# A change to a kernel

A Trainium2 kernel in raw Bass. Each change is traced through the code before it is run; then its result is given, and at the end why.

## The inputs

From the reference program:

~~~python
D_MODEL = 1024
BATCH = 1
SEQ = 1024
DEPTH = 1
D_FF = 2816
GLA_HEADS = 4
GLA_DK = D_MODEL // 2
GLA_DV = D_MODEL
GLA_HK = GLA_DK // GLA_HEADS
GLA_HV = GLA_DV // GLA_HEADS
GLA_GATE_RANK = 16
GLA_GATE_NORMALIZER = 16.0
GLA_CHUNK = 64
CONV_DIM = D_MODEL
CONV_WIDTH = 31
SPLIT_SIZES = (GLA_DK, GLA_DK, GLA_DV, GLA_GATE_RANK, GLA_DV, 2 * CONV_DIM, 2 * D_MODEL)
SPLIT_POINTS = tuple(int(s) for s in np.cumsum(SPLIT_SIZES)[:-1])
MIX_IN_WIDTH = int(sum(SPLIT_SIZES))
EPS = 1e-6
kernel_name = "hybrid_gla_conformer_conv_macaron"
_drawn_inputs = setup_inputs
def setup_inputs(seed: int = 0) -> dict:
    key = jax.random.key(seed)
    ks = jax.random.split(key, 24)
    f32 = jnp.float32
    L = DEPTH
    def nrm(k, shape, scale):
        return jax.random.normal(k, shape, f32) * scale
    def gain(k, shape):
        return 1.0 + 0.05 * jax.random.normal(k, shape, f32)
    return {
        "x": jax.random.normal(ks[0], (BATCH, SEQ, D_MODEL), f32),
        "ffn1_pre_g": gain(ks[1], (L, D_MODEL)),
        "ffn1_w_in": nrm(ks[2], (L, D_MODEL, 2 * D_FF), D_MODEL ** -0.5),
        "ffn1_w_out": nrm(ks[3], (L, D_FF, D_MODEL), D_FF ** -0.5),
        "ffn1_post_g": gain(ks[4], (L, D_MODEL)),
        "mix_pre_g": gain(ks[5], (L, D_MODEL)),
        "w_mix_in": nrm(ks[6], (L, D_MODEL, MIX_IN_WIDTH), D_MODEL ** -0.5),
        "gla_w_gate_up": nrm(ks[7], (L, GLA_GATE_RANK, GLA_DK), GLA_GATE_RANK ** -0.5),
        "gla_b_gate": nrm(ks[8], (L, GLA_DK), 0.1),
        "gla_norm_g": gain(ks[9], (L, GLA_HV)),
        "gla_w_proj": nrm(ks[10], (L, GLA_DV, D_MODEL), GLA_DV ** -0.5),
        "conv_dw_w": nrm(ks[11], (L, CONV_WIDTH, CONV_DIM), CONV_WIDTH ** -0.5),
        "conv_dw_b": nrm(ks[12], (L, CONV_DIM), 0.02),
        "conv_ln_g": gain(ks[13], (L, CONV_DIM)),
        "conv_ln_b": nrm(ks[14], (L, CONV_DIM), 0.02),
        "conv_w_proj": nrm(ks[15], (L, CONV_DIM, D_MODEL), CONV_DIM ** -0.5),
        "w_mix_out": nrm(ks[16], (L, D_MODEL, D_MODEL), D_MODEL ** -0.5),
        "mix_post_g": gain(ks[17], (L, D_MODEL)),
        "ffn2_pre_g": gain(ks[18], (L, D_MODEL)),
        "ffn2_w_in": nrm(ks[19], (L, D_MODEL, 2 * D_FF), D_MODEL ** -0.5),
        "ffn2_w_out": nrm(ks[20], (L, D_FF, D_MODEL), D_FF ** -0.5),
        "ffn2_post_g": gain(ks[21], (L, D_MODEL)),
    }
def setup_inputs(seed=0):
    import zlib
    import numpy as np
    out = dict(_drawn_inputs(seed))
    spreads = {}
    factors = {'conv_dw_b': 2.878, 'conv_ln_b': 5.617, 'ffn2_post_g': 3.473}
    for name, (base, spread) in spreads.items():
        noise = np.random.default_rng([zlib.crc32(name.encode()), seed]).standard_normal(out[name].shape)
        drawn = base * np.exp(spread * noise) if base else spread * noise
        out[name] = __import__('jax').numpy.asarray(drawn.astype(out[name].dtype))
    for name, factor in factors.items():
        out[name] = (out[name] * factor).astype(out[name].dtype)
    return out
~~~

## The kernel

This version passes the check below. Parts that the changes do not touch are left out, as marked.

~~~python
import concourse.bass as bass
from concourse import mybir
from contextlib import ExitStack
D, SEQ, DFF = 1024, 1024, 2816
HEADS, DK, DV, RANK = 4, 128, 256, 16
TAPS = 31
EPS = 1e-6
P = 128
KT = D // P
TT = SEQ // P
HALF = SEQ // 2
FB = DFF // P
# ... lines 13 to 19 left out
V_FFN1, V_MIX, V_FFN2, V_CB, V_LG, V_LB, V_BG, V_GN = 0, 8, 16, 24, 32, 40, 48, 52
VROWS = 54
S_HEAD = 0
# ... lines 23 to 36 left out
PRODUCTS = {"P1": ("A11", "B11", "X"), "P2": ("A12", "B21", "X"), "P3": ("S4", "B22", "W"), "P4": ("A22", "T4", "X"),
            "P5": ("S1", "T1", "Z"), "P6": ("S2", "T2", "Y"), "P7": ("S3", "T3", "Y")}
ORDER = ("P1", "P6", "P5", "P2", "P7", "P3", "P4")
SLOTS = [PRODUCTS[p][0] for p in ORDER]
# ... lines 41 to 48 left out
TAKES = ("U2", "U4", "C11", "U3", "C22", "C12", "C21")
# ... lines 50 to 52 left out
W_BASE = (0, 7 * FB - 10, 14 * FB - 13)
T_BASE = (0, 7 * FB - 14, 14 * FB - 21)
S_BASE = (0, 4 * FB - 8)
C_BASE = (0, FB - 2)
O_EXTRA = 16
NM = FB // 2
# ... lines 59 to 69 left out
def products_done(n, j, name):
    if isinstance(j, int) and j < 2:
        return P_BASE[n] + FRONT_P[n].index(name) + 1
    return P_BASE[n] + 7 * j - (3 if n else 6) + ORDER.index(name) + 1
def taken_by(n, j, name):
    if isinstance(j, int) and j < 2:
# ... lines 76 to 81 stand in the diff
    return W_BASE[n] + 7 * j - (3 if n else 10) + SLOTS.index(name) + 1
def fills_of(n, form):
    return N_X * n + 4 * (FILLS if n else XT_FILLS).index(form)
def out_step(l):
    return OUT_ORDER[l // NM], l % NM
# ... lines 87 to 97 left out
OT_EARLY = KT - 2
CT_KS = [7, 3, 0, 1, 2, 4, 5, 6]
OUT_KS = [0, 5, 1, 2, 3, 4, 6, 7]
POOL_TILES = (1, 3, 5)
# ... lines 102 to 111 stand in the diff
def build(nc, x, ffn1_w_in, ffn1_w_out, ffn1_post_g, w_mix_in, gla_w_gate_up, gla_w_proj, conv_w_proj,
          w_mix_out, mix_post_g, ffn2_pre_g, ffn2_w_in, ffn2_w_out, ffn2_post_g, xt_c_in, cols_c, taps_c,
          ident_c, masks_c, out):
    F32, FR, U8 = mybir.dt.float32, mybir.dt.float32r, mybir.dt.uint8
# ... lines 116 to 134 left out
    with ctx:
        BASE = -(-nc.sbuf_base // 32) * 32
        def at(name, kb, shape, dt=F32):
            return nc.alloc_sbuf_tensor_at(name, shape, dt, offset=BASE + int(kb * 1024))
        XH = at("XH", 0, [P, KT, SEQ], FR)
        XL = at("XL", 32, [P, KT, SEQ], FR)
        w_raw = at("w_raw", 64, [P, 2, KT, 256])
        w_h = at("w_h", 80, [P, 2, KT, 256], FR)
# ... lines 143 to 149 stand in the diff
        x_row = at("x_row", 168, [P, 2, HALF])
        o_raw = at("o_raw", 176, [P, 2, D])
        o_h = [at(f"o_h{k}", kb, [P, D], FR) for k, kb in enumerate((64, 0, 8, 16, 24, 72, 192.25, 200.25))]
        o_l = [at(f"o_l{k}", kb, [P, D], FR) for k, kb in enumerate((68, 4, 12, 20, 28, 76, 196.25, 108))]
# ... lines 154 to 160 left out
        XF = {f: (at(f"{f}h", kb, [P, 4, HALF], FR), at(f"{f}l", kb + 8, [P, 4, HALF], FR))
              for f, kb in {"B21": 0, "B22": 16, "T3": 32, "T1": 64, "B11": 144, "T2": 160, "T4": 176}.items()}
        XF["B12"] = (at("B12h", 176, [P, 4, HALF], FR), at("B12l", 184, [P, 4, HALF], FR))
        pw = at("pw", 48, [P, 2, 2, KT, P])
        ws = at("ws", 80, [P, 7, 2, 4, P], FR)
        u3 = at("u3", 108, [P, 2, 512])
        s_sum = at("s_sum", 192, [P, 3, 4, P])
        sb1 = at("sb1", 198, [P, 2, 512])
        u2 = at("u2", 128, [P, 2, 512])
        u4 = at("u4", 132, [P, 2, 512])
        hid = at("hid", 136, [P, 2, 2, 512])
        s_buf = at("s_buf", 112, [P, 4, HALF])
        T1 = at("T1_out", 0, [P, NM, HALF])
        T2 = at("T2_out", 22, [P, NM, HALF])
        B12 = at("B12_out", 64, [P, NM, HALF])
# ... lines 176 to 206 left out
        cols = at("cols", 206.75, [P, 64])
# ... lines 208 to 212 left out
        PU = nc.alloc_psum_tensor("PU", [P, 2, 2, 512], F32)
        PG = nc.alloc_psum_tensor("PG", [P, 2, 1024], F32)
        GL, CACC = PG[:, 0, :], PG[:, 1, :]
        BANK = {"X": [PU[:, p, 0, :] for p in range(2)], "Y": [PU[:, p, 1, :] for p in range(2)],
# ... lines 217 to 221 left out
        XB = [PU[:, 0, 0, :], PU[:, 0, 1, :], PU[:, 1, 1, :], PU[:, 1, 0, :]]
        YB = [PG[:, 0, 0:512], PG[:, 0, 512:1024], PG[:, 1, 0:512], PG[:, 1, 512:1024]]
        MIXB = [OUTB[0], OUTB[1], OUTB[3], OUTB[2]]
        def form_source(name, par):
            if name in ("S1", "S2", "S4"):
                return s_sum[:, ("S1", "S2", "S4").index(name), :, :]
            return {"A11": pw[:, par, 0, 0:4, :], "A12": pw[:, par, 0, 4:8, :],
                    "S3": pw[:, par, 1, 0:4, :], "A21": pw[:, par, 1, 0:4, :], "A22": pw[:, par, 1, 4:8, :]}[name]
# ... lines 230 to 240 left out
        gate_full = [sem("gate_full0"), sem("gate_full1")]
        up_full = [sem("up_full0"), sem("up_full1")]
        form_sum, form_hi, form_lo, p_done = sem("form_sum"), sem("form_hi"), sem("form_lo"), sem("p_done")
        p1_taken, taken, gated0, gated1 = sem("p1_taken"), sem("taken"), sem("gated0"), sem("gated1")
        hid_ready, s_part = sem("hid_ready"), sem("s_part")
        e_stored, o_stored, s_stored = sem("e_stored"), sem("o_stored"), sem("s_stored")
        tr_done, x_hi, x_lo, t12_sum, t34_sum = [sem(n) for n in ("tr_done", "x_hi", "x_lo", "t12_sum", "t34_sum")]
# ... lines 248 to 254 left out
        w0_in, w0_ready, xsq, xsq_sum, x_var, x_eps, x_rstd, x_diag, x_rows, row_copied = [sem(n) for n in (
            "w0_in", "w0_ready", "xsq", "xsq_sum", "x_var", "x_eps", "x_rstd", "x_diag", "x_rows", "row_copied")]
        g_scaled, g_half, x_norm, x_t = sem("g_scaled"), sem("g_half"), sem("x_norm"), sem("x_t")
# ... lines 258 to 282 left out
        def _(sp):
# ... lines 284 to 303 left out
            def residual(q, src, t):
                buf = xt_c[q][:, :] if t % 3 == 2 else xt[:, t % 3, :]
                sp.dma_start(buf, src[:, t, :]).then_inc(x_full[t % 3], 16)
            def store_x(q, dst, done, t):
                sp.wait_ge(x_new, 8 * q + t + 1)
                sp.dma_start(dst[:, t, :], FACC[:, t * D:(t + 1) * D]).then_inc(done[t], 16)
            def post_gain(q, g):
                sp.dma_start(gB[q][:, :], g[0, :].partition_broadcast(P)).then_inc(gb_full, 16)
            def pre_gain(g):
# ... lines 313 to 319 stand in the diff
            def up_raw(par, wv, j):
                sp.dma_start(pw[:, par, 1, :, :], wv[:, :, ds(DFF + j * P, P)]).then_inc(up_full[par], 16)
            def pair_raw(n, j, par, wv):
                if n == 0 and isinstance(j, int) and j == 2:
                    sp.wait_ge(p_done, products_done(0, 0, "U01"))
                else:
                    sp.wait_ge(form_lo, forms_done(n, j - 2, "A22"))
                gate_raw(par, wv, j)
                up_raw(par, wv, j)
            def store_even(n, m, src):
                sp.wait_ge(hid_ready, N_H * n + 4 * m + 2)
                sp.dma_start(f_d[ds(m, 1), :, F_A11, :].rearrange("a p t -> p (a t)"), src).then_inc(e_stored, 16)
            def store_odd_front():
                sp.wait_ge(hid_ready, 4)
                for form, src in ((F_A22, sb1[:, 1, :]), (F_A12, u3[:, 1, :])):
                    sp.dma_start(f_d[ds(0, 1), :, form, :].rearrange("a p t -> p (a t)"), src).then_inc(o_stored, 16)
            def store_odd(n, m):
                sp.wait_ge(hid_ready, N_H * n + 4 * m + 4)
                sp.dma_start(f_d[ds(m, 1), :, F_A22:F_A12 + 1, :].rearrange("a p f t -> p (a f t)"),
                             hid[:, 1, :, :].rearrange("p a t -> p (a t)")).then_inc(o_stored, 16)
            def store_sums(n, m):
                sp.wait_ge(s_part, 4 * NM * n + 4 * m + 4)
                sp.dma_start(f_d[ds(m, 1), :, F_S1:F_S4 + 1, :].rearrange("a p f t -> p (a f t)"),
                             s_buf[:, :, :].rearrange("p f t -> p (f t)")).then_inc(s_stored, 16)
            def hidden_phase(n, wv, ov):
                pair_raw(n, 2, 0, wv)
                if n:
                    store_even(n, 0, u3[:, 0, :])
                pair_raw(n, 3, 1, wv)
# ... lines 349 to 355 stand in the diff
                    pair_raw(n, 2 * i + 2, 0, wv)
                    store_even(n, i, hid[:, 0, 1, :])
                    pair_raw(n, 2 * i + 3, 1, wv)
# ... lines 359 to 391 left out
            def out_phase(n, ov, q, gain, src, dst, done):
                for l in range(RAWS, N_L):
# ... lines 394 to 404 left out
                    if l in (66, 68, 70, 72):
                        store_x(q, dst, done, l // 2 - 33)
                        residual(q, src, l // 2 - 30)
                for t in range(4, TT):
                    store_x(q, dst, done, t)
                    if t + 3 < TT:
                        residual(q, src, t + 3)
# ... lines 412 to 419 stand in the diff
            load_xt(0, 4)
            sp.dma_start(ident[:, :], ident_c).then_inc(ident_in, 16)
            for part in range(len(XT_PARTS[1])):
                load_xt(1, part)
# ... lines 424 to 548 left out
        def _(pe):
# ... lines 550 to 569 left out
            def rank_unit(u, half, ready):
                par, tok, cols = S_HEAD % 2, slice(half * HALF, (half + 1) * HALF), slice(0, 2 * RANK)
# ... lines 572 to 643 left out
            def product(n, name, j, par, slot=None, fills=None):
                form, xform, bank = PRODUCTS[name]
                front = isinstance(j, int) and j < 2
                slot = SLOTS.index(slot or form)
                hi, lo = XF[xform]
# ... lines 649 to 669 left out
            def whole(n, half, up):
# ... lines 671 to 676 left out
                for part in range(2):
                    form, xform = (("A11", "A12"), ("A21", "A22"))[up][part], f"B{part + 1}{half + 1}"
                    slot = SLOTS.index("S3" if form == "A21" else form)
                    hi, lo = XF[xform]
# ... lines 681 to 687 left out
            def x_transposes(n, form):
                tile0 = {"B11": 0, "B21": 0, "B12": 4, "B22": 4, "T1": 0, "T2": 4, "T3": 4, "T4": 0}[form]
                f0 = {"B11": 0, "B21": 4, "B12": 0, "B22": 4, "T1": 0, "T2": 4, "T3": 0, "T4": 4}[form]
                ready = {"B11": (xn_ready, 12), "B12": (xn_ready, 16), "T1": (t12_sum, 4),
                         "T2": (t12_sum, 8), "T3": (t34_sum, 4), "T4": (t34_sum, 8)}
                if form in ("B11", "B21"):
                    pe.wait_ge(y_drained, 14 if form == "B11" else 16)
                if form in ready:
                    pe.wait_ge(*ready[form])
                for k in range(4):
                    r = fills_of(n, form) + k
                    if form == "T3" and k == 2:
                        pe.wait_ge(gated1, FB * n + 1)
                    elif form == "T3" and k == 3:
                        pe.wait_ge(hid_ready, N_H * n + 2)
                    elif form != "B11":
                        pe.wait_ge(x_lo, r - 3)
                    for j in range(4):
# ... lines 706 to 722 stand in the diff
                pe.wait_ge(xsq_sum, 7 * half + 7)
                for c in range(4):
                    last = pe.matmul(BANK["YW"[half]][1][:, c:c + 1], s_x[:, half, c * P:(c + 1) * P], ones_m[:, 0:1],
                                     start=True, stop=True)
                last.then_inc(x_var, 1)
            def x_spread(half):
                pe.wait_ge(x_diag, half + 1)
                pe.matmul(BANK["YW"[half]][1], ones_m[:, :], diag_x[:, half, :], start=True, stop=True).then_inc(x_rows, 1)
            def pair_block(up, half, bank):
                if up:
                    pe.wait_ge(hid_ready, half + 1)
                dst = BANK[bank][1]
                for part in range(2):
                    form, slot = FRONT_W0[2 * up + part]
                    xform = f"B{part + 1}{half + 1}"
                    hi, lo = XF[xform]
                    w = SLOTS.index(slot)
                    pe.wait_ge(form_lo, forms_done(0, 1, form))
                    for k in range(4):
                        pe.wait_ge(x_lo, fills_of(0, xform) + k + 1)
                        pe.matmul(dst, ws[:, w, 0, k, :], hi[:, k, :], start=(part + k == 0), stop=False)
                        pe.matmul(dst, ws[:, w, 0, k, :], lo[:, k, :], start=False, stop=False)
                        last = pe.matmul(dst, ws[:, w, 1, k, :], hi[:, k, :], start=False, stop=(part + k == 4))
                last.then_inc(p_done, 1)
            def first_phase():
# ... lines 748 to 757 stand in the diff
                pair_block(1, 1, "W")
                for name in ORDER:
                    product(0, name, 2, 0, None, fills_of(0, PRODUCTS[name][1]))
                for name in ORDER:
# ... lines 762 to 838 left out
            def head(h, first):
# ... lines 840 to 896 left out
                if first:
                    s1 = S_HEAD + 1
# ... lines 899 to 1007 left out
            for i in range(4):
                for half in range(2):
                    ready = {n: (ct_lo, 8 * half + n + 1) for n in range(KT)} if i == 0 else None
# ... lines 1011 to 1015 left out
        def _(act):
            A = act.activation
            def hi(par, full, used, nblk=2):
# ... lines 1019 to 1084 left out
            def form(n, name, j, par, slot=None, freed=None):
                pairs = FB // 2 * n + (j // 2 if isinstance(j, int) else j[0])
                jj = j if isinstance(j, int) else j[1]
                if name in ("A11", "A12"):
                    act.wait_ge(gate_full[par], 16 * (pairs + 1))
                elif name in ("A21", "A22"):
                    act.wait_ge(up_full[par], 16 * (pairs + 1))
                else:
                    act.wait_ge(form_sum, S_BASE[n] + 4 * (jj - 2 + n) + SUMS.index(name) + 1)
                if freed is not None:
                    act.wait_ge(p_done, freed)
                A(ws[:, SLOTS.index(slot or name), 0, :, :], form_source(name, par), ACT.Copy).then_inc(form_hi, 1)
# ... lines 1097 to 1099 left out
            def x_fill(n, form, ks=range(4)):
                if form == "T4":
                    act.wait_ge(p_done, products_done(n, 0, "U01"))
                for k in ks:
                    act.wait_ge(tr_done, 4 * FILLS.index(form) + k + 1)
                    A(XF[form][0][:, k, :], TB[form][k], ACT.Copy).then_inc(x_hi, 1)
            def copy_p1(n, j, par):
                act.wait_ge(p_done, products_done(n, j, "P1"))
                if not isinstance(j, int) or j >= 2:
                    act.wait_ge(hid_ready, N_H * n + 2 * (j - 1))
                A(sb1[:, par, :], BANK["X"][par], ACT.Copy).then_inc(p1_taken, 1)
            def gate0(n, j, par):
                act.wait_ge(taken, taken_by(n, j, "C11"))
                buf = u3 if isinstance(j, int) and j < 2 else sb1
                A(buf[:, par, :], buf[:, par, :], ACT.Silu).then_inc(gated0, 1)
            def gate1(n, j, par):
                act.wait_ge(taken, taken_by(n, j, "C12"))
                A(u4[:, par, :], u4[:, par, :], ACT.Silu).then_inc(gated1, 1)
# ... lines 1118 to 1131 stand in the diff
                following("A12")
                gate0(n, j, par)
                following("S3")
                following("S4")
                gate1(n, j, par)
                following("A22")
            def x_square(half, k):
                act.wait_ge(xt_in[half][xt_part(half, k)], 16)
# ... lines 1140 to 1156 stand in the diff
            def raw_gate(half):
                act.wait_ge(g_scaled, half + 1)
                buf = (sb1, u3)[half][:, 0, :]
                A(buf, buf, ACT.Silu).then_inc((gated0, gated1)[half], 1)
            def pair_gate(half):
                act.wait_ge(p_done, products_done(0, 1, f"G1{half}"))
                A((sb1, u3)[half][:, 1, :], BANK["XZ"[half]][1], ACT.Silu).then_inc((gated0, gated1)[half], 1)
            def form0(i):
                name, slot = FRONT_W0[i]
                form(0, name, 1, 1, slot)
            def first_front():
                act.wait_ge(cols_in, 16)
                for half in range(2):
                    for k in range(KT):
# ... lines 1171 to 1199 stand in the diff
                    form(n, "S2", 2, 0, None, products_done(n, 1, "P6"))
                    form(n, "S1", 2, 0, None, products_done(n, 1, "P5"))
                    form(n, "A12", 2, 0, None, products_done(n, 0, "G01"))
                    form(n, "S3", 2, 0, None, products_done(n, 1, "P7"))
# ... lines 1204 to 1213 stand in the diff
                hidden_pair(n, FB - 1, 1, None, {"S3": lambda: step_hi(n, 0), "A22": lambda: step_hi(n, 1)})
            def set_free(n, l):
                name, m = out_step(l)
                if m < NM - TAIL.get(name, 1):
                    act.wait_ge(step_done, N_FREED * n + whole_steps(l + 1))
                else:
                    act.wait_ge(o_done, N_OUT * n + 4 * (l // NM) + 4)
            def step_hi(n, l):
# ... lines 1222 to 1226 left out
                if l < 2:
                    act.wait_ge(p_done, products_done(n, FB - 1, "P6"))
# ... lines 1229 to 1276 left out
            def s2(t):
# ... lines 1278 to 1297 left out
            def head(h, first, final):
                u0 = U_HEAD + 16 * h
                g0 = G_HEAD + 16 * h
                def ahead(j, nblk=2):
# ... lines 1302 to 1318 left out
                if first:
                    def og_tmp(half, d, muls):
# ... lines 1321 to 1323 left out
                        bank = PU[:, d, 1 - d, :]
# ... lines 1325 to 1480 left out
            def s1(t):
                square1(t, 1, y_drained, 2 * t + 2)
            def s2(t):
# ... lines 1484 to 1497 left out
        def _(dve):
            TT_, STT, TS = dve.tensor_tensor, dve.scalar_tensor_tensor, dve.tensor_scalar
# ... lines 1500 to 1567 left out
            def x_rest(n, form, ks=range(4)):
                for k in ks:
                    dve.wait_ge(x_hi, N_X * n + 4 * FILLS.index(form) + k + 1)
                    hi, lo = XF[form]
                    TT_(lo[:, k, :], TB[form][k], hi[:, k, :], ALU.subtract).then_inc(x_lo, 1)
            def sums(n, j, par, pairs):
                a11, a12, a21, a22 = (form_source(f, par) for f in ("A11", "A12", "S3", "A22"))
                s1, s2, s4 = (form_source(f, par) for f in ("S1", "S2", "S4"))
                done = S_BASE[n] + 4 * (j - 2 + n)
                dve.wait_ge(gate_full[par], 16 * (FB // 2 * n + pairs + 1))
                dve.wait_ge(up_full[par], 16 * (FB // 2 * n + pairs + 1))
                if not isinstance(j, int) or j > 2 or (n and j == 2):
                    dve.wait_ge(form_lo, forms_done(n, j - 1, "S4"))
                elif n:
                    dve.wait_ge(form_lo, W_BASE[n])
                TT_(s1, a21, a22, ALU.add).then_inc(form_sum, 1)
                TT_(a21, a11, a21, ALU.subtract).then_inc(form_sum, 1)
                dve.wait_ge(form_sum, done + 1)
                TT_(s2, s1, a11, ALU.subtract).then_inc(form_sum, 1)
                dve.wait_ge(form_sum, done + 3)
                TT_(s4, a12, s2, ALU.subtract).then_inc(form_sum, 1)
            def done_product(n, j, name):
                dve.wait_ge(p_done, products_done(n, j, name))
            def take(n, j, par, name):
                front = isinstance(j, int) and j < 2
                c11, c21 = (u3, sb1) if front else (sb1, u3)
                product, needs, buf, dst = {
                    "C11": ("P2", None, sb1, c11), "U2": ("P6", None, sb1, u2), "U4": ("P5", "U2", u2, u4),
                    "U3": ("P7", "U2", u2, c21), "C22": ("P5", "U3", c21, u2), "C12": ("P3", "U4", u4, u4),
                    "C21": ("P4", "U3", c21, c21)}[name]
                done_product(n, j, product)
                if front and name == "U2":
                    dve.wait_ge(t34_sum, 8)
                if needs:
                    dve.wait_ge(taken, taken_by(n, j, needs))
                else:
                    dve.wait_ge(p1_taken, C_BASE[n] + j - 1 + n)
                TT_(dst[:, par, :], BANK[PRODUCTS[product][2]][par], buf[:, par, :], ALU.add).then_inc(taken, 1)
            def hidden1(n, j, par):
                dve.wait_ge(gated1, FB * n + j + 1)
                dve.wait_ge(taken, taken_by(n, j, "C22"))
                if par == 0:
                    dve.wait_ge(e_stored, 16 * NM * n + 16 * pair_of(j))
                elif n or not isinstance(j, int) or j > 1:
                    dve.wait_ge(o_stored, 16 * NM * n + 16 * pair_of(j) + O_EXTRA)
                TT_(hid[:, par, 1, :], u2[:, par, :], u4[:, par, :], ALU.mult).then_inc(hid_ready, 1)
            def hidden0(n, j, par):
                dve.wait_ge(gated0, FB * n + j + 1)
                dve.wait_ge(taken, taken_by(n, j, "C21"))
                TT_(hid[:, par, 0, :], u3[:, par, :], sb1[:, par, :], ALU.mult).then_inc(hid_ready, 1)
            def whole_hidden(n, half):
                done_product(n, 0, f"U0{half}")
                dve.wait_ge((gated0, gated1)[half], FB * n + 1)
                buf = (sb1, u3)[half][:, 0, :]
                TT_(buf, BANK["Y"][0], buf, ALU.mult).then_inc(hid_ready, 1)
# ... lines 1623 to 1630 stand in the diff
                    step_lo(n, 0)
                take(n, j, par, "C12")
                if last:
                    step_lo(n, 1)
                take(n, j, par, "C21")
                hidden1(n, j, par)
                hidden0(n, j, par)
            def hidden_sums(n, m, e, parts=range(4), o=None):
                e0, e1 = e
                o0, o1 = o or (hid[:, 1, 0, :], hid[:, 1, 1, :])
                done = 4 * NM * n + 4 * m
                if 0 in parts:
                    dve.wait_ge(hid_ready, N_H * n + 4 * m + 4)
                    if n or not isinstance(m, int) or m:
                        dve.wait_ge(s_stored, 16 * NM * n + 16 * m)
                    TT_(s_buf[:, 0, :], e0, o0, ALU.add).then_inc(s_part, 1)
                if 1 in parts:
                    TT_(s_buf[:, 2, :], e1, e0, ALU.subtract).then_inc(s_part, 1)
                if 2 in parts:
                    dve.wait_ge(s_part, done + 1)
                    TT_(s_buf[:, 1, :], s_buf[:, 0, :], e1, ALU.subtract).then_inc(s_part, 1)
                if 3 in parts:
                    dve.wait_ge(s_part, done + 3)
                    TT_(s_buf[:, 3, :], o1, s_buf[:, 1, :], ALU.subtract).then_inc(s_part, 1)
            def hidden_phase(n):
                evens = hid[:, 0, 0, :], hid[:, 0, 1, :]
                if n:
# ... lines 1658 to 1661 left out
                    for name in ("C12", "U3", "C22", "C21"):
                        take(n, 1, 1, name)
                    hidden1(n, 1, 1)
                    hidden0(n, 1, 1)
# ... lines 1666 to 1675 stand in the diff
                    sums(n, 2 * i + 2, 0, i + 1)
                    hidden_pair(n, 2 * i + 1, 1)
                    hidden_sums(n, i, evens)
                sums(n, FB - 1, 1, FB // 2 - 1)
# ... lines 1680 to 1713 left out
            def drain(n, name, t):
                q, base = OUT_ORDER.index(name), N_DRAIN * n
                bank = (XB, YB)[q % 2][t]
# ... lines 1717 to 1764 left out
            def w0_scale(i):
                up, k = ((0, slice(0, 4)), (0, slice(4, 8)), (1, slice(0, 8)))[i]
# ... lines 1767 to 1769 left out
            def xsq_add(half, k):
# ... lines 1771 to 1773 left out
                first = sq_x[:, (KT * half) % 4, :] if k == 1 else s_x[:, half, :]
                TT_(s_x[:, half, :], first, sq_x[:, (KT * half + k) % 4, :], ALU.add).then_inc(xsq_sum, 1)
            def x_eps_add(half):
                dve.wait_ge(x_var, half + 1)
                TS(st[:, 8 * half:8 * half + 4], BANK["YW"[half]][1][:, 0:4], EPS, None, ALU.add).then_inc(x_eps, 1)
            def x_diagonal(half):
                dve.wait_ge(x_rstd, half + 1)
                for c in range(4):
                    last = TS(diag_x[:, half, c * P:(c + 1) * P], ident[:, :], st[:, 8 * half + 4 + c:8 * half + 5 + c],
                              float(D), ALU.mult, ALU.mult)
                last.then_inc(x_diag, 1)
            def g_scale(half):
# ... lines 1786 to 1815 stand in the diff
                buf = (sb1, u3)[half][:, 1, :]
                TT_(buf, BANK["YW"[half]][1], buf, ALU.mult).then_inc(hid_ready, 1)
            def first_front():
# ... lines 1819 to 1821 left out
                dve.wait_ge(gate_full[0], 16)
# ... lines 1823 to 1825 left out
                dve.wait_ge(up_full[0], 16)
# ... lines 1827 to 1830 left out
                    xsq_add(1, k)
                dve.wait_ge(ident_in, 16)
                x_diagonal(0)
# ... lines 1834 to 1859 stand in the diff
                sums(n, 1, 1, 0)
                x_rest(n, "B12")
                x_rest(n, "B22")
# ... lines 1863 to 1889 left out
            def taps(h, a, first, last):
                per = 2 * TAPS - 1
                for w in range(first, last):
                    tap = cw[:, ds(8 * w + a + 2 * h, 1)]
                    for half in range(2):
                        n = 2 * w + half
                        tok = slice(half * HALF, (half + 1) * HALF)
                        src = ub[:, a, half * HALF + w:half * HALF + w + HALF]
# ... lines 1898 to 2124 left out
        def _(pool):
            PT, PS = pool.tensor_tensor, pool.tensor_scalar
            def lo(s, par, nblk=2):
# ... lines 2128 to 2130 left out
            def form_rest(n, name, j, par, slot=None):
                pool.wait_ge(form_hi, forms_done(n, j, name))
                i = SLOTS.index(slot or name)
                PT(ws[:, i, 1, :, :], form_source(name, par), ws[:, i, 0, :, :], ALU.subtract).then_inc(form_lo, 1)
# ... lines 2135 to 2139 left out
            def t3_sum(n, t):
                pool.wait_ge(t12_sum, t + 1)
                pool.wait_ge(tr_done, 12)
                PT(quarter(t + 4, 0), quarter(t + 4, 1), quarter(t + 4, 0), ALU.subtract).then_inc(t34_sum, 1)
            def t4_sum(n, t):
                pool.wait_ge(t12_sum, 4 + t + 1)
                PT(quarter(t, 1), quarter(t, 1), quarter(t + 4, 1), ALU.subtract).then_inc(t34_sum, 1)
# ... lines 2147 to 2152 left out
                    t4_sum(n, t)
                front_forms(n, 9, 11)
            def x_pow(half):
# ... lines 2156 to 2186 stand in the diff
                        form_rest(n, name, 2, 0)
                else:
                    first_front()
                for name in SLOTS:
# ... lines 2191 to 2195 left out
            def olo(n):
                k = OUT_KS[n]
                pool.wait_ge(o_hi, n + 1)
                PT(o_l[k][:, :], o_raw[:, n % 2, :], o_h[k][:, :], ALU.subtract).then_inc(o_lo, 1)
# ... lines 2200 to 2268 left out
            def head(h, first, final):
                s0 = S_HEAD + 8 * h
                un = U_HEAD // 2 + 8 * h
                def ahead(j, nblk=2):
# ... lines 2273 to 2379 left out
~~~

## The check

Each version is built for the chip and then run in the instruction-level simulator with its race detector on. The run must end, and the outputs must be finite and agree with the reference within bounds. A version can fail by a data race, a semaphore race, a deadlock, NaN or inf, wrong values, a read of memory that it has not written, or a refusal by the build. The simulator fills memory that was never written with NaN and refuses most reads of bytes that still belong to an earlier tile. The race detector takes semaphore waits and drains, with what follows from them, as order. Queue order serves between TensorE's matmuls and transposes, except in the row-tile case below; on another engine it does not order a compute instruction's write after an earlier compute instruction's read, whatever the distance. It also counts as data races, when nothing orders them, two engines on one PSUM bank and 32-partition quadrant, reads included; two matmuls from different row tiles of one tiling mode into one bank and quadrant; and two Pool instructions in which different Q7 cores both read or both write the same 16 partitions, the cores being counted from each operand's start partition. A wait on an engine's compute instruction covers its earlier compute instructions. Most reads of SBUF or PSUM bytes last written under another tensor's name are refused, padding included.

## Change 1, to the kernel above

~~~diff
--- before.py
+++ after.py
@@ -76,6 +76,8 @@
         return T_BASE[n] + FRONT_T.index(name) + 1
     return T_BASE[n] + 7 * (j - 2 + n) + TAKES.index(name) + 1
 def forms_done(n, j, name):
+    if n == 0 and isinstance(j, int) and j == 2:
+        return W_BASE[n] + 4 + FRONT_W2.index(name) + 1
     if isinstance(j, int) and j < 2:
         front = [f[:2] for f in FRONT_W].index((name, j)) if n else [f[0] for f in FRONT_W0].index(name)
         return W_BASE[n] + front + 1
@@ -102,10 +104,13 @@
 def multiplied(q, t):
     tiles = [(a, b) for a in range(3) for b in POOL_TILES if b < 4 or a == 1]
     return tiles.index((q, t)) + 1
-XT_FILLS = ("B11", "B21", "B12", "B22", "T1", "T3", "T2", "T4")
+XT_FILLS = ("B11", "B21", "B12", "B22", "T2", "T1", "T3", "T4")
 XT_SUMS = ("T1", "T3", "T2", "T4")
-XT_PLACE = {"B11": (0, 0), "B21": (0, 4), "B12": (1, 0), "B22": (1, 4), "T1": (0, 0), "T3": (1, 0), "T2": (1, 4), "T4": (0, 4)}
+XT_PIECE = {"B12": 0, "T3": 0, "B21": 1, "T4": 1, "B11": 2, "T1": 2, "B22": 3, "T2": 3}
+FRONT_W2 = ("S2", "S1", "A11", "A12", "S3", "S4", "A22")
 XT_PARTS = (((0, 1), (1, 2), (2, 4), (4, 6), (6, 8)), ((0, 2), (2, 4), (4, 6), (6, 8)))
+def xt_piece(half, k):
+    return XT_PIECE[f"B{k // 4 + 1}{half + 1}"]
 def xt_part(half, k):
     return next(i for i, (a, b) in enumerate(XT_PARTS[half]) if a <= k < b)
 J_OG0, J_OG1, J_QK, J_V, J_CA, J_CB, J_G0, J_G1 = range(8)
@@ -143,7 +148,9 @@
         w_l = at("w_l", 96, [P, 2, KT, 256], FR)
         FACC = at("FACC", 112, [P, TT * D])
         HW = [at(f"HW{half}", kb, [P, KT, 2, HALF], FR) for half, kb in enumerate((112, 144))]
-        XT = at("XT", 112, [P, KT, SEQ])
+        XT = at("XT", 112, [P, 4, 4, HALF])
+        XN = at("XN", 32, [P, 2, 4, HALF])
+        E = at("E_front", 100, [P, 2, HALF])
         sq_x = at("sq_x", 160, [P, 4, HALF])
         s_x = at("s_x", 64, [P, 2, HALF])
         diag_x = at("diag_x", 192, [P, 2, HALF])
@@ -313,7 +320,7 @@
                 sp.dma_start(gP[:, :], g[0, :].partition_broadcast(P)).then_inc(gain_in, 16)
             def load_xt(half, part):
                 a, b = XT_PARTS[half][part]
-                sp.dma_start(XT[:, a:b, half * HALF:(half + 1) * HALF],
+                sp.dma_start(XT[:, xt_piece(half, a), a % 4:a % 4 + b - a, :],
                              xt_c_in[half, a:b, :, :].rearrange("k p t -> p k t")).then_inc(xt_in[half][part], 16)
             def gate_raw(par, wv, j):
                 sp.dma_start(pw[:, par, 0, :, :], wv[:, :, ds(j * P, P)]).then_inc(gate_full[par], 16)
@@ -349,7 +356,7 @@
                 if n:
                     store_odd(n, 0)
                 else:
-                    store_even(n, 0, u3[:, 0, :])
+                    store_even(n, 0, E[:, 1, :])
                     store_odd_front()
                 store_sums(n, 0)
                 with sp.Fori(1, NM - 1) as i:
@@ -412,8 +419,8 @@
             sp.dma_start(cols[:, 0:VROWS], cols_c).then_inc(cols_in, 16)
             sp.dma_start(pw[:, 0, 0, 0:4, :], w1v[:, 0:4, 0:P]).then_inc(w0_in, 16)
             load_xt(0, 0)
+            load_xt(0, 1)
             sp.dma_start(pw[:, 0, 0, 4:8, :], w1v[:, 4:8, 0:P]).then_inc(gate_full[0], 16)
-            load_xt(0, 1)
             load_xt(0, 2)
             load_xt(0, 3)
             up_raw(0, w1v, 0)
@@ -706,17 +713,17 @@
                         c = (tile0 + j) * D + (f0 + k) * P
                         last = pe.transpose(TB[form][k][:, j * P:(j + 1) * P], FACC[:, c:c + P], ident[:, :])
                     last.then_inc(tr_done, 1)
-            def raw_block(up, half, bank, halfway=None):
+            def raw_block(up, half, bank, spread=None):
                 dst = BANK[bank][0]
                 for k in range(KT):
-                    if k == 4 and halfway:
-                        halfway(half)
+                    if spread is not None and k == (6 if spread else 4):
+                        x_spread(spread)
                     if up == 0:
                         pe.wait_ge(w0_ready, 1 + k // 4)
                         pe.wait_ge(xt_in[half][xt_part(half, k)], 16)
                     elif k == 0:
                         pe.wait_ge(w0_ready, 3)
-                    last = pe.matmul(dst, pw[:, 0, up, k, :], XT[:, k, half * HALF:(half + 1) * HALF],
+                    last = pe.matmul(dst, pw[:, 0, up, k, :], XT[:, xt_piece(half, k), k % 4, :],
                                      start=(k == 0), stop=(k == KT - 1))
                 last.then_inc(p_done, 1)
             def x_mean(half):
@@ -748,10 +755,10 @@
                 pe.wait_ge(const_set, 3)
                 raw_block(0, 0, "X")
                 x_mean(0)
-                raw_block(1, 0, "Y", x_spread)
-                raw_block(0, 1, "Z")
+                raw_block(1, 0, "Y", 0)
                 x_mean(1)
-                raw_block(1, 1, "W", x_spread)
+                raw_block(0, 1, "Z", 1)
+                raw_block(1, 1, "W")
                 pair_block(0, 0, "X")
                 pair_block(1, 0, "Y")
                 pair_block(0, 1, "Z")
@@ -1118,14 +1125,15 @@
             def whole_gate(n, half):
                 act.wait_ge(p_done, products_done(n, 0, f"G0{half}"))
                 A((sb1, u3)[half][:, 0, :], BANK["X"][0], ACT.Silu).then_inc((gated0, gated1)[half], 1)
-            def hidden_pair(n, j, par, ahead, extra=None):
+            def hidden_pair(n, j, par, ahead, extra=None, copy=True):
                 def following(name):
                     if ahead:
                         done = products_done(n, j, next(p for p in ORDER if PRODUCTS[p][0] == name))
                         form(n, name, ahead, 1 - par, None, done)
                     elif extra and name in extra:
                         extra[name]()
-                copy_p1(n, j, par)
+                if copy:
+                    copy_p1(n, j, par)
                 following("A11")
                 following("S2")
                 following("S1")
@@ -1140,17 +1148,17 @@
                 i = KT * half + k
                 if i >= 4:
                     act.wait_ge(xsq_sum, 7 * ((i - 4) // KT) + max((i - 4) % KT, 1))
-                A(sq_x[:, i % 4, :], XT[:, k, half * HALF:(half + 1) * HALF], ACT.Square).then_inc(xsq, 1)
-            def xt_fill(form, ks=range(4)):
-                half, k0 = XT_PLACE[form]
+                A(sq_x[:, i % 4, :], XT[:, xt_piece(half, k), k % 4, :], ACT.Square).then_inc(xsq, 1)
+            def xt_fill(form):
+                src = XN[:, int(form[1]) - 1, :, :] if form in ("B12", "B22") else XT[:, XT_PIECE[form], :, :]
                 if form == "T4":
                     act.wait_ge(p_done, products_done(0, 1, "U11"))
-                for k in ks:
+                for k in range(4):
                     if form[0] == "B":
                         act.wait_ge(x_norm, fills_of(0, form) + k + 1)
-                    else:
-                        act.wait_ge(x_t, 4 * XT_SUMS.index(form) + k + 1)
-                    A(XF[form][0][:, k, :], XT[:, k0 + k, half * HALF:(half + 1) * HALF], ACT.Copy).then_inc(x_hi, 1)
+                    elif k == 0:
+                        act.wait_ge(x_t, XT_SUMS.index(form) + 1)
+                    A(XF[form][0][:, k, :], src[:, k, :], ACT.Copy).then_inc(x_hi, 1)
             def copy_row(half):
                 act.wait_ge(x_rows, half + 1)
                 A(x_row[:, half, :], BANK["YW"[half]][1], ACT.Copy).then_inc(row_copied, 1)
@@ -1171,29 +1179,33 @@
                         x_square(half, k)
                 copy_row(0)
                 raw_gate(0)
-                form0(0)
+                for i in range(4):
+                    form0(i)
                 xt_fill("B11")
-                form0(1)
+                copy_row(1)
                 xt_fill("B21")
-                form0(2), form0(3)
-                copy_row(1)
                 raw_gate(1)
                 xt_fill("B12")
                 xt_fill("B22")
                 pair_gate(0)
+                form(0, "S2", 2, 0)
+                form(0, "S1", 2, 0)
+                xt_fill("T2")
+                form(0, "A11", 2, 0, None, products_done(0, 1, "G11"))
+                pair_gate(1)
                 xt_fill("T1")
+                form(0, "A12", 2, 0, None, products_done(0, 1, "G11"))
                 xt_fill("T3")
-                pair_gate(1)
-                form(0, "A11", 2, 0, None, products_done(0, 1, "G11"))
-                form(0, "S2", 2, 0)
-                xt_fill("T2")
-                form(0, "S1", 2, 0)
-                form(0, "A12", 2, 0, None, products_done(0, 1, "G11"))
+                form(0, "S3", 2, 0, None, products_done(0, 1, "U11"))
+                copy_p1(0, 2, 0)
+                act.wait_ge(s_part, 4)
+                act.wait_ge(e_stored, 16)
+                form(0, "S4", 2, 0)
                 xt_fill("T4")
-                form(0, "S3", 2, 0, None, products_done(0, 1, "U11"))
-                form(0, "S4", 2, 0)
                 form(0, "A22", 2, 0, None, products_done(0, 1, "U11"))
                 act.wait_ge(o_stored, 32)
+                hidden_pair(0, 2, 0, 3, None, False)
+                hidden_pair(0, 3, 1, 4)
             def hidden_phase(n):
                 if n:
                     form(n, "A11", 2, 0, None, products_done(n, 0, "G01"))
@@ -1204,10 +1216,10 @@
                     form(n, "S4", 2, 0, None, products_done(n, 1, "P3"))
                     gate1(n, 1, 1)
                     form(n, "A22", 2, 0, None, products_done(n, 1, "P4"))
+                    act.wait_ge(s_part, 4 * NM * n + 4)
                 else:
                     first_front()
-                act.wait_ge(s_part, 4 * NM * n + 4)
-                with act.Fori(1, FB // 2 - 1) as i:
+                with act.Fori(1 if n else 2, FB // 2 - 1) as i:
                     hidden_pair(n, 2 * i, 0, (i, 2 * i + 1))
                     hidden_pair(n, 2 * i + 1, 1, (i + 1, 2 * i + 2))
                 hidden_pair(n, FB - 2, 0, FB - 1)
@@ -1623,8 +1635,8 @@
             index = {}
             def pair_of(j):
                 return j // 2 if isinstance(j, int) else index["i"]
-            def hidden_pair(n, j, par, last=False):
-                for name in TAKES[:5]:
+            def hidden_pair(n, j, par, last=False, first=0):
+                for name in TAKES[first:5]:
                     if name != "C11" or not isinstance(j, int) or j > 1:
                         take(n, j, par, name)
                 if last:
@@ -1666,10 +1678,8 @@
                     hidden_sums(n, 0, (sb1[:, 0, :], u3[:, 0, :]))
                 else:
                     first_front()
-                    hidden_sums(n, 0, (sb1[:, 0, :], u3[:, 0, :]), range(4), (sb1[:, 1, :], u3[:, 1, :]))
-                    dve.wait_ge(o_stored, 32)
                 dve.wait_ge(e_stored, 16 * NM * n + 16)
-                with dve.Fori(1, FB // 2 - 1) as i:
+                with dve.Fori(1 if n else 2, FB // 2 - 1) as i:
                     index["i"] = i
                     sums(n, 2 * i + 1, 1, i)
                     hidden_pair(n, 2 * i, 0)
@@ -1786,30 +1796,44 @@
                 dve.wait_ge(row_copied, half + 1)
                 dve.wait_ge(p_done, products_done(0, 0, f"G0{half}"))
                 TT_((sb1, u3)[half][:, 0, :], BANK["XZ"[half]][0], x_row[:, half, :], ALU.mult).then_inc(g_scaled, 1)
-            def xt_norm(form, k):
-                half, k0 = XT_PLACE[form]
-                x = XT[:, k0 + k, half * HALF:(half + 1) * HALF]
-                STT(x, x, cols[:, V_FFN1 + k0 + k:V_FFN1 + k0 + k + 1], x_row[:, half, :], ALU.mult, ALU.mult)\
-                    .then_inc(x_norm, 1)
-            def xt_rest(form, k):
-                half, k0 = XT_PLACE[form]
-                dve.wait_ge(x_hi, 4 * XT_FILLS.index(form) + k + 1)
+            def xt_norm(form):
+                half, k0 = int(form[2]) - 1, 4 * (int(form[1]) - 1)
+                if half == 0:
+                    dve.wait_ge(p_done, products_done(0, 0, "U00"))
+                for k in range(4):
+                    x = XT[:, XT_PIECE[form], k, :]
+                    to = XN[:, int(form[1]) - 1, k, :] if half else x
+                    STT(to, x, cols[:, V_FFN1 + k0 + k:V_FFN1 + k0 + k + 1], BANK["YW"[half]][1], ALU.mult, ALU.mult)\
+                        .then_inc(x_norm, 1)
+            def xt_rest(form):
+                src = XN[:, int(form[1]) - 1, :, :] if form in ("B12", "B22") else XT[:, XT_PIECE[form], :, :]
+                dve.wait_ge(x_hi, fills_of(0, form) + 4)
                 hi, lo = XF[form]
-                TT_(lo[:, k, :], XT[:, k0 + k, half * HALF:(half + 1) * HALF], hi[:, k, :], ALU.subtract).then_inc(x_lo, 1)
-            def xt_form(form):
-                half = XT_PLACE[form][0]
-                dve.wait_ge(p_done, products_done(0, 0, f"U0{half}"))
-                xt_norm(form, 0)
-                for k in range(1, 4):
-                    xt_norm(form, k)
-                    xt_rest(form, k - 1)
-                xt_rest(form, 3)
+                TT_(lo[:, :, :], src, hi[:, :, :], ALU.subtract).then_inc(x_lo, 4)
+            def xt_sum(form):
+                t1, t2, t3, t4 = (XT[:, XT_PIECE[f], :, :] for f in ("T1", "T2", "T3", "T4"))
+                dst, a, b = {"T1": (t1, XN[:, 0, :, :], t1), "T3": (t3, XN[:, 1, :, :], XN[:, 0, :, :]),
+                             "T2": (t2, XN[:, 1, :, :], t1), "T4": (t4, t4, t2)}[form]
+                if form == "T1":
+                    dve.wait_ge(x_norm, 16)
+                elif form == "T3":
+                    dve.wait_ge(p_done, products_done(0, 0, "U01"))
+                elif form == "T2":
+                    dve.wait_ge(x_t, 1)
+                else:
+                    dve.wait_ge(x_t, 3)
+                TT_(dst, a, b, ALU.subtract).then_inc(x_t, 1)
+            def form_rest(name):
+                dve.wait_ge(form_hi, forms_done(0, 2, name))
+                i = SLOTS.index(name)
+                TT_(ws[:, i, 1, :, :], form_source(name, 0), ws[:, i, 0, :, :], ALU.subtract).then_inc(form_lo, 1)
             def raw_hidden(half):
                 dve.wait_ge((gated0, gated1)[half], 1)
                 buf = (sb1, u3)[half][:, 0, :]
-                TT_(buf, buf, x_row[:, half, :], ALU.mult).then_inc(g_half, 1)
+                TT_(buf, BANK["YW"[half]][1], buf, ALU.mult).then_inc(g_half, 1)
                 dve.wait_ge(g_half, half + 1)
-                TT_(buf, BANK["YW"[half]][0], buf, ALU.mult).then_inc(hid_ready, 1)
+                dve.wait_ge(p_done, products_done(0, 0, f"U0{half}"))
+                TT_(E[:, half, :], BANK["YW"[half]][0], buf, ALU.mult).then_inc(hid_ready, 1)
             def pair_hidden(half):
                 done_product(0, 1, f"U1{half}")
                 dve.wait_ge((gated0, gated1)[half], 2)
@@ -1834,26 +1858,48 @@
                 for k in range(4, 8):
                     xsq_add(1, k)
                 g_scale(0)
-                xt_form("B11")
-                xt_form("B21")
+                x_eps_add(1)
+                xt_norm("B11")
+                x_diagonal(1)
+                xt_norm("B21")
+                xt_rest("B11")
+                xt_rest("B21")
+                g_scale(1)
                 raw_hidden(0)
-                x_eps_add(1)
-                x_diagonal(1)
-                g_scale(1)
-                xt_form("B12")
-                xt_form("B22")
+                xt_norm("B12")
+                xt_norm("B22")
+                xt_rest("B12")
+                xt_rest("B22")
                 raw_hidden(1)
-                sums(0, 2, 0, 1)
-                for k in range(4):
-                    xt_rest("T1", k)
+                xt_sum("T1")
+                xt_sum("T3")
+                xt_sum("T2")
                 pair_hidden(0)
-                for k in range(4):
-                    xt_rest("T3", k)
-                for k in range(4):
-                    xt_rest("T2", k)
+                xt_rest("T2")
+                dve.wait_ge(form_lo, forms_done(0, 2, "S1"))
+                form_rest("A11")
+                xt_rest("T1")
                 pair_hidden(1)
-                for k in range(4):
-                    xt_rest("T4", k)
+                form_rest("A12")
+                xt_rest("T3")
+                form_rest("S3")
+                dve.wait_ge(x_lo, fills_of(0, "T1") + 4)
+                take(0, 2, 0, "U2")
+                dve.wait_ge(x_lo, fills_of(0, "T3") + 4)
+                hidden_sums(0, 0, (E[:, 0, :], E[:, 1, :]), range(4), (sb1[:, 1, :], u3[:, 1, :]))
+                take(0, 2, 0, "U4")
+                form_rest("S4")
+                xt_sum("T4")
+                take(0, 2, 0, "C11")
+                xt_rest("T4")
+                form_rest("A22")
+                dve.wait_ge(o_stored, 32)
+                dve.wait_ge(e_stored, 16)
+                sums(0, 3, 1, 1)
+                hidden_pair(0, 2, 0, False, 3)
+                sums(0, 4, 0, 2)
+                hidden_pair(0, 3, 1)
+                hidden_sums(0, 1, (hid[:, 0, 0, :], hid[:, 0, 1, :]))
             def front_rest(n):
                 for t in range(4):
                     t1_sum(n, t)
@@ -2156,31 +2202,26 @@
                 pool.wait_ge(x_eps, half + 1)
                 a = 8 * half
                 PT(st[:, a + 4:a + 8], st[:, a:a + 4], half_c[:, 0:4], ALU.pow).then_inc(x_rstd, 1)
-            def xt_sum(form):
-                dst, a, b, ready = {"T1": ("B11", "B12", "B11", "B12"), "T3": ("B12", "B22", "B12", "B22"),
-                                    "T2": ("B22", "B22", "B11", "B22"), "T4": ("B21", "B21", "B22", "B21")}[form]
-                for k in range(4):
-                    out, x, y = [XT[:, XT_PLACE[f][1] + k, XT_PLACE[f][0] * HALF:(XT_PLACE[f][0] + 1) * HALF]
-                                 for f in (dst, a, b)]
-                    pool.wait_ge(x_norm, fills_of(0, ready) + k + 1)
-                    pool.wait_ge(x_lo, fills_of(0, dst) + k + 1)
-                    if form == "T3":
-                        pool.wait_ge(x_t, k + 1)
-                    elif form != "T1":
-                        pool.wait_ge(x_t, 4 * XT_SUMS.index(form) + k - 3)
-                    PT(out, x, y, ALU.subtract).then_inc(x_t, 1)
+            def form_sums(j, par):
+                a11, a12, a21, a22 = (form_source(f, par) for f in ("A11", "A12", "S3", "A22"))
+                s1, s2, s4 = (form_source(f, par) for f in ("S1", "S2", "S4"))
+                pool.wait_ge(gate_full[par], 16 * (j // 2 + 1))
+                pool.wait_ge(up_full[par], 16 * (j // 2 + 1))
+                done = S_BASE[0] + 4 * (j - 2)
+                PT(s1, a21, a22, ALU.add).then_inc(form_sum, 1)
+                PT(a21, a11, a21, ALU.subtract).then_inc(form_sum, 1)
+                pool.wait_ge(form_sum, done + 1)
+                PT(s2, s1, a11, ALU.subtract).then_inc(form_sum, 1)
+                pool.wait_ge(form_sum, done + 3)
+                PT(s4, a12, s2, ALU.subtract).then_inc(form_sum, 1)
             def first_front():
                 x_pow(0)
+                x_pow(1)
                 form_rest(0, "A11", 1, 1), form_rest(0, "A12", 1, 1)
-                x_pow(1)
                 form_rest(0, "A21", 1, 1, "S3"), form_rest(0, "A22", 1, 1)
-                xt_sum("T1")
-                xt_sum("T3")
-                form_rest(0, "A11", 2, 0), form_rest(0, "S2", 2, 0)
-                xt_sum("T2")
-                form_rest(0, "S1", 2, 0), form_rest(0, "A12", 2, 0)
-                xt_sum("T4")
-                form_rest(0, "S3", 2, 0), form_rest(0, "S4", 2, 0), form_rest(0, "A22", 2, 0)
+                form_sums(2, 0)
+                form_rest(0, "S2", 2, 0), form_rest(0, "S1", 2, 0)
+                pool.wait_ge(form_lo, forms_done(0, 2, "A22"))
             def hidden_phase(n):
                 if n:
                     for name in SLOTS:
~~~

### Trace

1. The diff in order.
- `forms_done` gets a case for n=0, j=2 using `FRONT_W2`.
- `XT_FILLS` is reordered (T2 before T1). `XT_PIECE` replaces `XT_PLACE`.
- `XT` becomes [P,4,4,512] at 112 KiB. `XN` is new at 32 and `E` is new at 100.
- SP: `load_xt` uses pieces, `store_even` reads `E[:,1,:]`, and one load moves earlier.
- PE: `x_spread` and `x_mean(1)` move.
- ACT: the order of `first_front` changes, pairs 2 and 3 are peeled, and its loop starts at 2.
- DVE: norms read PSUM, rests are whole-form with `then_inc(x_lo, 4)`, x sums and five weight rests move here, and pairs 2 and 3 are peeled.
- Pool: `form_sums(2,0)` is added and `xt_sum` goes.

2. Bytes in KiB. The XT pieces are 0: 112–120, 1: 120–128, 2: 128–136, 3: 136–144, the old total of 32. `XN` is 32–48, which is exactly T3 (hi 32–40, lo 40–48). `ws` is 80–108 with 4 per slot, and `SLOTS` is A11,S2,S1,A12,S3,S4,A22. `E` at 100–104 is therefore the S4 slot. The front forms printed with slots use A11, A12, S3 and A22 (0, 3, 4, 6), so `E` is clear of them.

3. Does S4 overwrite `E` too early? ACT waits `s_part` 4 (DVE's sums have read `E`) and `e_stored` 16 (the DMA has read `E[:,1,:]`) before `form(0, "S4", 2, 0)`. DVE's low half waits `form_hi` behind that. Ordered.

4. PE start-up. `x_mean(1)` waits `xsq_sum` 14, which needs ACT squares and DVE adds. In `raw_block(0,1,"Z",1)`, k==6 waits `x_diag` 2. DVE reaches `x_diagonal(1)` after `g_scale(0)` (G00, `row_copied` 1), `x_eps_add(1)` (`x_var` 2) and `xt_norm("B11")` (U00). None of these needs G01. Pool's `x_pow(1)` needs `x_eps` 2 and now stands before its rests. There is no cycle.

5. PSUM. `xt_norm` reads bank Y[1] or W[1] beside an SBUF operand. The Trainium skill's PSUM page allows VectorE one PSUM tensor input, so it is legal. ACT's `copy_row` reads the same bank. Can they overlap? `g_scale(0)` and `g_scale(1)` wait `row_copied` 1 and 2 before norms of that half. PE's next writes to Y[1] and W[1] are `pair_block(1,half)`, waiting `hid_ready` half+1, incremented after `raw_hidden`'s last read. `raw_hidden` reads bank [0] behind its new U0half wait.

6. x counters. Norms run B11,B21,B12,B22, giving `x_norm` 16. ACT fills run B11,B21,B12,B22,T2,T1,T3,T4, as in `XT_FILLS`, and DVE's rests follow the same order, so `x_lo` goes 4,8,…,32. Sums T1,T3,T2,T4 give `x_t` 1..4; fills wait 3,1,2,4 for T2,T1,T3,T4.

7. In-place hazards.
- T1 writes piece 2. ACT's B11 fill was awaited by `xt_rest`, and DVE's own read of it is covered by `x_norm` 16, since later norms complete after it.
- T3 and T2 write pieces 0 and 3. PE's reads end at U01 (awaited at T3) and DVE's norm reads are within `x_norm` 16.
- T4 writes piece 1. `x_t` 3 covers the earlier B21 rest.
- Formulas are B12−B11, B22−B12, B22−T1 and B21−T2, as before.
- T3 hi over `XN[0]`: ACT waits `x_t` 2, and in fact 3 from the T2 fill. T3 lo over `XN[1]`: DVE waits `x_hi`, which follows ACT's wait for `x_t` 3, so the T2 read is complete.
- T2 hi/lo over `sq_x` and `x_row`: the row reads precede `g_scaled`, awaited by `raw_gate(1)` on ACT, and DVE waits the T2 fill.
- T4 over B12: ACT waits U11.

8. Names over XT. `u2` and `u4` (128–136) are written after `x_lo` for T1 is full. `s_buf` (112–120) follows `x_lo` for T3. `hid` (136–144) overlays T2, whose last reader is the T4 sum; `xt_rest("T4")` waits a fill behind `x_t` 4. Closed.

9. `form_sums` on Pool writes 192–198 over `diag_x`. Is `x_spread(1)` finished? `gate_full[0]` 32 comes from a DMA that SP issues after U01, and that matmul is issued after `x_spread(1)` on TensorE. A wait on a compute instruction covers that engine's earlier compute instructions, so the diagonal reads have ended, and so have PE's reads of raw `pw[:,0]`.

10. Inside it, `PT(s1, a21, a22)` then `PT(a21, a11, a21)` has no wait between: a write after a read on Pool. Taken literally, the check's rule could flag this. The identical pair in `sums` on DVE, also without a wait, gives no report in a version stated to pass, which is evidence but not proof for Pool. The Trainium skill's GPSIMD page says core k serves partitions 16k..16k+15 of each instruction, and danger arises when another core wrote them. Both operands start at partition 0, so each core meets only its own bytes. The `s2` and `s4` reads have waits `done + 1` and `done + 3`. This stays the residual risk.

11. Form counters, `W_BASE[0]`=0. ACT emits S2,S1,A11,A12,S3,S4,A22, so `form_hi` is 5..11, the order of `FRONT_W2`. Pool increments `form_lo` to 5 and 6, DVE waits 6 and takes 7..11, and Pool waits 11 before going on. Two incrementers are thus ordered. For `form_sum`, Pool gives 1..4, and DVE's first (5) follows `form_rest("S4")`, behind 4. `sums(0,3)` waits `form_lo` 10, so all `s_sum` reads are done. The loop's `forms_done` at j=2 for A22 is still 7·2−10+7 = 11.

12. Slot reuse: A11 and A12 wait G11, S3 and A22 wait U11, S2 and S1 are unused slots.

13. Handshake. ACT `copy_p1(0,2,0)` needs P1 (`form_lo` 7) and `hid_ready` 2, and overwrites `sb1[:,0]`, no longer needed as the hidden lies in `E`. DVE U2 needs P6 (S2, T2) and `p1_taken` 1. `hidden_sums` then gives `s_part` 4 and releases ACT's S4. U4 needs P5 (S1, T1). C11 needs P2 (A12). T4 and A22 then free P4. SP reaches the E store after pair 3's load, needing only `form_lo` 4. No cycle in the printed lines.

14. Peeled trips. `hidden_pair(...,3)` runs `TAKES[3:5]` then C12 and C21; U2, U4, C11 came before, so `taken` order holds. `sums(0,4,0,2)` waits `gate_full[0]` 48, from a load after `form_lo` 11, already reached, and `form_lo` 17 from ACT's pair 2. Hidden j=2 and 3 bring `hid_ready` to 8, what `hidden_sums(0,1)` awaits, with `s_stored` 16. `o_stored` 32 guards `sb1[:,1]` and `u3[:,1]`. Loops at 2 continue with `sums(5)`; the last trip and tail are unchanged. For n=1, ACT keeps its `s_part` wait inside the branch.

15. `then_inc(x_lo, 4)` is an unusual compute increment. The Trainium skill gives 1 for compute semaphores; whether the builder refuses 4 is not settled by any printed line. The values awaited are consistent.

16. Weighing: no certain fault appears. The riskiest new access is S4's form over `E`, closed by `act.wait_ge(e_stored, 16)` with `act.wait_ge(s_part, 4)`. Pool's in-place sum and the increment of 4 remain small doubts. The forecast is a pass.

Verdict before the run: it passes the check (chance of passing: 80 in 100).

### Result

The version passed the check. It also gave the right result on a Trainium2 chip.

## Why change 1 passed

A near version failed with a semaphore race:

~~~text
SemaphoreRace: SP (I-14771) waits for semaphore $122 form_lo >= 11, which can be met by DVE (I-10563) (incremented it to 10), DVE (I-10572) (incremented it to 11) and also by DVE (I-10563) (incremented it to 10), Pool (I-14024) (incremented it to 12): on hardware the wait may pass after either.
~~~

From that version to this one:

~~~diff
--- before.py
+++ after.py
@@ -2222,4 +2222,5 @@
                 form_sums(2, 0)
                 form_rest(0, "S2", 2, 0), form_rest(0, "S1", 2, 0)
+                pool.wait_ge(form_lo, forms_done(0, 2, "A22"))
             def hidden_phase(n):
                 if n:
~~~

The easiest place to break was the `form_lo` count, which now has two incrementing engines. After the four front forms, Pool's S2 and S1 bring it to 5 and 6. DVE, behind `dve.wait_ge(form_lo, forms_done(0, 2, "S1"))`, gives 7 to 11 with `form_rest("A11")` through `form_rest("A22")`. Pool's next increment belongs to pair 3's A11.

That form is gated by `form_hi` 12, which ACT can reach while DVE's A22 rest is unfinished. The added `pool.wait_ge(form_lo, forms_done(0, 2, "A22"))`, 0 + 4 + 6 + 1 = 11, holds Pool until DVE has finished.

The near version lacks only this line. Its message shows the result: SP's wait for `form_lo >= 11` could be met by DVE (10, then 11), or by DVE at 10 plus the Pool increment booked as 12. SP's wait is likely the one in `pair_raw` for j=4, whose load into `pw[:, 0]` could then overwrite A22 while DVE's `form_rest("A22")` reads it. That overwrite is inferred from the code (not run).

The deciding rule comes from the message: an increment that a wait does not count must not be able to meet it. In the kernel before the change Pool made all seven j=2 increments itself, so its own sequence numbered them.

The trace in hindsight. The forecast was right. Step 11 decided it: "Pool waits 11 before going on. Two incrementers are thus ordered." The recount agrees: 5 and 6 from Pool, 7 to 11 from DVE, 12 from Pool. It names the protecting line's value but does not follow what SP's load would do without it.

Step 12's slots for the front forms rest on `FRONT_W0`, which is left out, though Pool's printed rests agree.

Step 10's doubt about Pool's unwaited write after a read is settled for the checker: this pair was not reported. Step 15's doubt is settled too: `then_inc(x_lo, 4)` was accepted by the build, and this version gave the right result on the chip.

To carry over. When part of a sequence of increments on one semaphore moves to a second engine, check both handovers: each engine's next increment must be ordered after the other's last one, or after every wait that counts that one and not the next, or a third engine's wait can be met by the wrong increment.
